# A change to a kernel

A Trainium2 kernel in raw Bass. Each change is traced through the code before it is run; then its result is given, and at the end why.

## The inputs

From the reference program:

~~~python
D_MODEL = 1024
BATCH = 1
SEQ = 512
DEPTH = 1
HEAD_DIM = 64
FOX_HEADS = 8
SWA_Q_HEADS = 8
SWA_KV_HEADS = 2
SWA_GROUP = SWA_Q_HEADS // SWA_KV_HEADS
WINDOW = 128
Q_BLOCK = 128
D_FF = 2816
ROPE_THETA = 10000.0
RMS_EPS = 1e-6
FOX_WIDTH = FOX_HEADS * HEAD_DIM
SWA_Q_WIDTH = SWA_Q_HEADS * HEAD_DIM
SWA_KV_WIDTH = SWA_KV_HEADS * HEAD_DIM
IN_SPLIT_SIZES = (FOX_WIDTH, FOX_WIDTH, FOX_WIDTH, FOX_HEADS, SWA_Q_WIDTH, SWA_KV_WIDTH, SWA_KV_WIDTH, D_MODEL, D_MODEL)
IN_COLS = sum(IN_SPLIT_SIZES)
kernel_name = "hybrid_fox_swa_sink_macaron"
_drawn_inputs = setup_inputs
def setup_inputs(seed: int = 0) -> dict:
    key = jax.random.key(seed)
    ks = jax.random.split(key, 20)
    f32 = jnp.float32
    def dense(k, fan_in, fan_out):
        return jax.random.normal(k, (DEPTH, fan_in, fan_out), f32) * fan_in ** -0.5
    def gain(k):
        return 1.0 + 0.05 * jax.random.normal(k, (DEPTH, D_MODEL), f32)
    return {
        "x": jax.random.normal(ks[0], (BATCH, SEQ, D_MODEL), f32),
        "ffn1_pre_g": gain(ks[1]),
        "ffn1_post_g": gain(ks[2]),
        "ffn1_w_gate": dense(ks[3], D_MODEL, D_FF),
        "ffn1_w_up": dense(ks[4], D_MODEL, D_FF),
        "ffn1_w_down": dense(ks[5], D_FF, D_MODEL),
        "mix_pre_g": gain(ks[6]),
        "mix_post_g": gain(ks[7]),
        "w_in": dense(ks[8], D_MODEL, IN_COLS),
        "fox_forget_bias": 1.0 + 3.0 * jax.random.uniform(ks[9], (DEPTH, FOX_HEADS), f32),
        "swa_sinks": 0.5 * jax.random.normal(ks[10], (DEPTH, SWA_Q_HEADS), f32),
        "w_branch_fox": dense(ks[11], FOX_WIDTH, D_MODEL),
        "w_branch_swa": dense(ks[12], SWA_Q_WIDTH, D_MODEL),
        "w_out": dense(ks[13], D_MODEL, D_MODEL),
        "ffn2_pre_g": gain(ks[14]),
        "ffn2_post_g": gain(ks[15]),
        "ffn2_w_gate": dense(ks[16], D_MODEL, D_FF),
        "ffn2_w_up": dense(ks[17], D_MODEL, D_FF),
        "ffn2_w_down": dense(ks[18], D_FF, D_MODEL),
    }
def setup_inputs(seed=0):
    import zlib
    import numpy as np
    out = dict(_drawn_inputs(seed))
    spreads = {}
    factors = {'swa_sinks': 8.0, 'ffn2_post_g': 3.62}
    for name, (base, spread) in spreads.items():
        noise = np.random.default_rng([zlib.crc32(name.encode()), seed]).standard_normal(out[name].shape)
        drawn = base * np.exp(spread * noise) if base else spread * noise
        out[name] = __import__('jax').numpy.asarray(drawn.astype(out[name].dtype))
    for name, factor in factors.items():
        out[name] = (out[name] * factor).astype(out[name].dtype)
    return out
~~~

## The kernel

This version passes the check below. Parts that the changes do not touch are left out, as marked.

~~~python
from contextlib import ExitStack
import numpy as np
import concourse.bass as bass
from concourse import mybir
F32 = mybir.dt.float32
F32R = mybir.dt.float32r
ACT = mybir.ActivationFunctionType
ALU = mybir.AluOpType
AX = mybir.AxisListType
P = 128
D = 1024
S = 512
F = 2816
DH = 64
HEADS = 8
KD = D // P
KF = F // P
TB = S // P
EPS = 1e-6
SCALE = DH ** -0.5
MASKED = -(2.0 ** 126)
DVE_TILES = 6
RING = 4
UNIT = 8 * P
DOWN_PARTS = (6, 5, 6, 5)
DOWN_FROM = (0, 6, 11, 17)
X_PARTS = ((0,), (1,), (2, 3), (4, 5), (6, 7))
# ... lines 28 to 34 stand in the diff
MIX_UNITS = OUT + KD
# ... lines 36 to 41 stand in the diff
            return ctx.enter_context(nc.sbuf_tensor(name, shape, dt))
        def sem(name):
            return ctx.enter_context(nc.semaphore(name))
        xs_hi = sb("xs_hi", [P, KD, S], F32R)
        xs_lo_at = -(-nc.sbuf_base // 32) * 32
        xs_lo = sb("xs_lo", [P, KD, S], F32R)
        h_hi = sb("h_hi", [P, KF, S], F32R)
        h_lo = sb("h_lo", [P, KF, S], F32R)
# ... lines 50 to 54 left out
        cum_r = sb("cum_r", [P, S], F32R)
        x = sb("x", [P, KD, S])
        raw = sb("raw", [P, RING, UNIT])
        tmp = sb("tmp", [P, 4, S])
        gate_b = sb("gate_b", [P, KD, S])
        rsb = sb("rsb", [P, S])
# ... lines 61 to 67 left out
        rs = sb("rs", [P, TB])
# ... lines 69 to 73 left out
        y = nc.alloc_sbuf_tensor_at("y", [P, KD, S], F32, offset=xs_lo_at)
        ps = ctx.enter_context(nc.psum_tensor("ps", [P, 8, S], F32))
# ... lines 76 to 79 left out
        v_hi = h_hi[:, T_V:T_V + 5, :].rearrange("p a b -> p (a b)").rearrange("p (t c) -> p t c", t=TB)
        v_lo = h_lo[:, T_V:T_V + 5, :].rearrange("p a b -> p (a b)").rearrange("p (t c) -> p t c", t=TB)
        pt_hi, pt_lo = h_hi[:, T_PT:T_PT + 4, :], h_lo[:, T_PT:T_PT + 4, :]
# ... lines 83 to 87 left out
        w_lo_made = sem("w_lo_made")
        w_used = sem("w_used")
# ... lines 90 to 95 left out
        pre = [{n: sem(f"pre{i}_{n}") for n in ("hi", "lo", "sq", "acc", "ss", "ms", "rs", "diag", "bc", "rsb")}
               for i in range(3)]
        post = [{n: sem(f"post{i}_{n}") for n in ("sq", "acc", "ss", "ms", "rs", "diag", "bc", "t", "x")}
                for i in range(3)]
        ffn = [{n: sem(f"ffn{i}_{n}") for n in ("scaled", "silu", "prod", "hi", "lo", "evac")} for i in range(2)]
        proj_evac = sem("proj_evac")
# ... lines 102 to 104 left out
        v_hi_made = sem("v_hi_made")
        rope_scaled = sem("rope_scaled")
        rope_parts = sem("rope_parts")
        fgate = sem("fgate")
        fgate_act = sem("fgate_act")
        fox = {n: sem(f"fox_{n}") for n in ("score", "max", "exp", "rec", "norm", "tr", "pth", "ptl", "pv", "oh", "ol")}
        swa = {n: sem(f"swa_{n}") for n in ("score", "rawmax", "max", "exp", "sum", "rec", "norm", "tr", "pth", "ptl",
                                            "pv", "oh")}
        mix_evac = sem("mix_evac")
# ... lines 114 to 129 left out
        def _(sp):
            def load(u0, i, src, elems):
                if not (isinstance(i, int) and u0 + RING * i < RING):
                    sp.wait_ge(w_lo_made, RING * i + (u0 - RING + 1))
# ... lines 134 to 186 left out
        def _(pe):
            def product(o, st, mv, first=False, last=False):
                nc.tensor.matmul(o, st[0], mv[0], start=first, stop=False, skip_group_check=True)
                nc.tensor.matmul(o, st[0], mv[1], start=False, stop=False, skip_group_check=True)
                return nc.tensor.matmul(o, st[1], mv[0], start=False, stop=last, skip_group_check=True)
            def wblock(u0, k, width=P):
                s = u0 % RING
                return w_hi[:, s, k * width:(k + 1) * width], w_lo[:, s, k * width:(k + 1) * width]
            def xtile(k, a=0, b=S):
                return xs_hi[:, k, a:b], xs_lo[:, k, a:b]
            def htile(k, a=0, b=S):
                return h_hi[:, k, a:b], h_lo[:, k, a:b]
# ... lines 199 to 214 left out
            def broadcast_factor(n, bank):
                pe.wait_ge(n["diag"], 1)
                nc.tensor.matmul(ps[:, bank, :], ones[:, :], tmp[:, 3, :], start=True, stop=True).then_inc(n["bc"], 1)
            def first_group(base, n, width):
                for k in range(KD // 2):
                    pe.wait_ge(n["lo"], k + 1)
                    for j in range(width):
                        if k == 0:
                            pe.wait_ge(w_lo_made, base + j + 1)
                        product(ps[:, j, :], wblock(base + j, k), xtile(k), first=(k == 0))
                for j in range(width):
# ... lines 226 to 229 left out
                    last.then_inc(w_used, 1)
            def project(u0, i, bank):
                pe.wait_ge(w_lo_made, RING * i + (u0 + 1))
                for k in range(KD):
                    last = product(ps[:, bank, :], wblock(u0, k), xtile(k), first=(k == 0), last=(k == KD - 1))
                last.then_inc(w_used, 1)
# ... lines 236 to 240 left out
            def run_ffn(base, f, npre, npost):
# ... lines 242 to 260 left out
                with pe.Fori(0, KD // 2) as i:
                    for j in range(2):
                        pe.wait_ge(f["evac"], 2 * i + (KF - 1 + j))
                        for c in range(4):
                            u0 = base + GATE_UP_UNITS + 4 * j + c
                            pe.wait_ge(w_lo_made, 8 * i + (u0 + 1))
# ... lines 267 to 270 left out
                            last.then_inc(w_used, 1)
                post_norm(npost)
            def gate_half(v, half):
                u0 = MIX + GATES + v
                if half == 0:
                    pe.wait_ge(w_lo_made, u0 + 1)
                    if v:
                        pe.wait_ge(gate_evac, v)
                for k in range(4 * half, 4 * half + 4):
                    last = product(ps[:, 7, :], wblock(u0, k), xtile(k), first=(k == 0), last=(k == KD - 1))
                if half:
                    last.then_inc(w_used, 1)
            def fox_masks(h):
                for b in range(TB):
                    if h:
                        pe.wait_ge(fox["exp"], 4 * (h - 1) + b + 1)
                    nc.tensor.matmul(ps[:, b, b * P:(b + 1) * P], ident_r[:, :], mask_r[:, 1, :],
                                     start=True, stop=False, skip_group_check=True)
            def fox_scores(h, blocks):
                r = DH * (h % 2)
                q, k = T_QA + h // 2, T_KA + h // 2
                for b in blocks:
# ... lines 293 to 296 left out
                    product(o, (h_hi[r:r + DH, q, b * P:n], h_lo[r:r + DH, q, b * P:n]),
                            (h_hi[r:r + DH, k, 0:n], h_lo[r:r + DH, k, 0:n]), last=True).then_inc(fox["score"], 1)
            def fox_transpose(h, blocks):
                for b in blocks:
                    pe.wait_ge(fox["norm"], 4 * h + b + 1)
                    if 4 * h + b >= 2:
                        pe.wait_ge(fox["ptl"], 4 * h + b - 1)
# ... lines 304 to 306 left out
                    last.then_inc(fox["tr"], 1)
            def fox_values(h):
                pe.wait_ge(fox["ptl"], 4 * (h + 1))
                if h:
                    pe.wait_ge(fox["ol"], h)
                c = P * (h // 2)
                for j in range(TB):
                    last = product(ps[:, 6, j * P:S], (v_hi[:, j, c:c + P], v_lo[:, j, c:c + P]),
                                   (pt_hi[:, j, j * P:S], pt_lo[:, j, j * P:S]), first=(j == 0), last=(j == TB - 1))
                last.then_inc(fox["pv"], 1)
            def swa_scores(h):
                r = DH * (h % 2)
                q = T_QB + h // 2
                if h == 0:
                    pe.wait_ge(fox["exp"], 4 * HEADS)
                elif h >= 2:
# ... lines 323 to 334 left out
                for b in range(TB):
                    k0, k1 = max(0, b - 1) * P, (b + 1) * P
                    last = product(place(b)[:, 2 * P - (k1 - k0):2 * P],
                                   (h_hi[r:r + DH, q, b * P:k1], h_lo[r:r + DH, q, b * P:k1]),
                                   (h_hi[r:r + DH, T_KB, k0:k1], h_lo[r:r + DH, T_KB, k0:k1]), last=True)
                last.then_inc(swa["score"], 1)
            def swa_transpose(h):
                pe.wait_ge(swa["norm"], h + 1)
                if h == 0:
                    pe.wait_ge(fox["ptl"], 4 * HEADS)
# ... lines 345 to 353 left out
            def swa_values(h):
                pe.wait_ge(swa["ptl"], 2 * (h + 1))
                if h == 0:
                    pe.wait_ge(fox["ol"], HEADS)
                else:
                    pe.wait_ge(mix_evac, h)
                c = P * (HEADS // 2)
                for j in range(TB):
                    n = min(2 * P, S - j * P)
                    last = product(ps[:, 6, j * P:j * P + n], (v_hi[:, j, c:c + P], v_lo[:, j, c:c + P]),
# ... lines 364 to 369 stand in the diff
                sum_squares(npre)
                project(MIX + K_A, 0, 4)
                broadcast_factor(npre, 7)
                project(MIX + K_A + 1, 0, 5)
                for t in (2, 3):
# ... lines 375 to 394 stand in the diff
                    for k in range(KD):
# ... lines 396 to 409 stand in the diff
                        fox_masks(h + 1)
                        fox_scores(h + 1, (0, 1))
                        fox_transpose(h, (2,))
                        fox_scores(h + 1, (2,))
                        fox_transpose(h, (3,))
                        fox_scores(h + 1, (3,))
# ... lines 416 to 449 stand in the diff
                        u0 = MIX + OUT + j
                        pe.wait_ge(w_lo_made, 4 * i + (u0 + 1))
                        pe.wait_ge(merged_lo, KD - 1)
                        for k in range(KD):
                            if k == KD - 1:
                                pe.wait_ge(merged_lo, KD)
                            last = product(ps[:, j % 2, :], wblock(u0, k), htile(T_MERGED + k),
                                           first=(k == 0), last=(k == KD - 1))
                        last.then_inc(w_used, 1)
# ... lines 459 to 464 left out
        def _(act):
            def split_hi(u0, i=0, elems=UNIT):
                s, n = loads_of(u0)
                act.wait_ge(w_loaded[s], 16 * i + n)
                if not (isinstance(i, int) and u0 + RING * i < RING):
                    act.wait_ge(w_used, RING * i + (u0 - RING + 1))
                nc.scalar.activation(w_hi[:, s, 0:elems], raw[:, s, 0:elems], ACT.Copy).then_inc(w_hi_made, 1)
            def copy_factor(n):
                act.wait_ge(n["bc"], 1)
                nc.scalar.activation(rsb[:, :], ps[:, 7, :], ACT.Copy).then_inc(n["rsb"], 1)
            def high_input(k, n, g):
                nc.scalar.activation(xs_hi[:, k, :], x[:, k, :], ACT.Copy, scale=gain[:, g, k:k + 1]).then_inc(n["hi"], 1)
# ... lines 477 to 480 left out
            def result_tile(d0, i, bank, n, g, used, evac, unit=None, at=0, elems=UNIT):
                d = i + d0
                act.wait_ge(w_used, used)
                act.wait_ge(n["acc"], d + 1)
                nc.scalar.activation(sq[:, d0 % 2, :], ps[:, bank, :], ACT.Square).then_inc(n["sq"], 1)
                if unit is not None:
                    split_hi(unit, at, elems)
                nc.scalar.activation(y[:, bass.ds(d, 1), :].rearrange("p a b -> p (a b)"), ps[:, bank, :], ACT.Copy,
                                     scale=gain[:, g, bass.ds(d, 1)]).then_inc(evac, 1)
# ... lines 490 to 494 left out
            def run_ffn(base, f, npre, npost, gpost, nnext, gnext, next_base):
                for j in range(4):
                    split_hi(base + 4 + j)
                copy_factor(npre)
                def activate(t, i=0):
# ... lines 500 to 502 left out
                    nc.scalar.activation(h_hi[:, bass.ds(i + t, 1), :].rearrange("p a b -> p (a b)"), tmp[:, 2, :],
                                         ACT.Copy).then_inc(f["hi"], 1)
                activate(0)
                activate(1)
                def tile(t, i):
                    for j in range(2):
                        split_hi(base + 2 * t + 4 + j, i)
                    activate(t, 2 * i)
                with act.Fori(0, (KF - 4) // 2) as i:
                    tile(2, i)
                    tile(3, i)
                for t in (KF - 2, KF - 1):
                    for j in range(2):
                        c = 2 * (t - KF + 2) + j
                        split_hi(base + GATE_UP_UNITS + c, 0, DOWN_PARTS[c] * P)
                    activate(t)
                def down(d0, i, sizes, u0):
                    used = 4 * i + (base + GATE_UP_UNITS + 4 * d0 + 4)
                    for c in range(3):
                        split_hi(u0 + c, i, sizes[c] * P)
                    result_tile(d0, i, d0 % 2, npost, gpost, used, f["evac"], u0 + 3, i, sizes[3] * P)
                u0 = base + GATE_UP_UNITS + 4
                with act.Fori(0, (KD - 2) // 2) as i:
# ... lines 526 to 534 left out
            def high_part(n, dst):
                if n < 8:
                    act.wait_ge(proj_evac, n + 1)
                else:
                    act.wait_ge(proj_val, n - 7)
                nc.scalar.activation(dst, tmp[:, 2 + n % 2, :], ACT.Copy).then_inc(proj_hi, 1)
            def fox_exp(h, blocks):
                for b in blocks:
                    act.wait_ge(fox["max"], 4 * h + b + 1)
                    if h:
                        act.wait_ge(fox["tr"], 4 * (h - 1) + b + 1)
                    n = (b + 1) * P
                    nc.scalar.activation(tmp[:, b, 0:n], ps[:, b, 0:n], ACT.Exp, bias=negmax[:, 0, b:b + 1],
                                         accum_out=rowsum[:, 0, b:b + 1]).then_inc(fox["exp"], 1)
            def swa_exp(h):
# ... lines 550 to 552 left out
                if h == 0:
                    act.wait_ge(fox["tr"], 4 * HEADS)
                elif h >= 2:
# ... lines 556 to 561 left out
            def run_mixer():
                for j in range(4):
                    split_hi(MIX + 4 + j)
                copy_factor(pre[1])
                for t in range(4):
                    high_part(t, h_hi[:, T_QA + t, :])
                for t in range(4):
                    split_hi(MIX + K_A + t + 4)
                    high_part(4 + t, h_hi[:, T_KA + t, :])
                split_hi(MIX + FG + 4)
                act.wait_ge(fgate, 3)
                nc.scalar.activation(tmp[0:HEADS, 1, :], tmp[0:HEADS, 1, :], ACT.Exp).then_inc(fgate_act, 1)
                act.wait_ge(fgate_act, 1)
                nc.scalar.activation(tmp[0:HEADS, 1, :], tmp[0:HEADS, 1, :], ACT.Ln, bias=1.0).then_inc(fgate_act, 1)
                act.wait_ge(fgate, 4)
# ... lines 577 to 592 stand in the diff
                                         scale=rs[:, t:t + 1]).then_inc(v_hi_made, 1)
                def fox_high(h, blocks):
                    for b in blocks:
                        act.wait_ge(fox["tr"], 4 * h + b + 1)
                        if b == 0 and h:
                            act.wait_ge(fox["pv"], h)
# ... lines 599 to 604 stand in the diff
                        fox_high(h, (0, 1))
                        fox_exp(h + 1, (0, 1))
                        fox_high(h, (2,))
                        fox_exp(h + 1, (2,))
                        fox_high(h, (3,))
                        fox_exp(h + 1, (3,))
# ... lines 611 to 617 stand in the diff
                                         ACT.Copy).then_inc(fox["oh"], 1)
                for h in range(HEADS):
                    for g, n in ((0, 512), (1, 384)):
                        act.wait_ge(swa["tr"], 2 * h + g + 1)
                        if g == 0 and h >= 2:
                            act.wait_ge(swa["pv"], h - 1)
                        if g == 0 and h < 2:
                            act.wait_ge(fox["pv"], HEADS)
                        nc.scalar.activation(ptb_hi[:, h % 2, 512 * g:512 * g + n], ps[:, 4 + g, 0:n],
# ... lines 627 to 638 stand in the diff
                        at = bass.ds(4 * i + j, 1)
                        for g in (x, gate_b):
                            v = g[:, at, :].rearrange("p a b -> p (a b)")
                            last = nc.scalar.activation(v, v, ACT.Sigmoid)
                        last.then_inc(gate_sig, 1)
                        split_hi(MIX + BRANCH + j + 4, i)
                        act.wait_ge(merged_val, 4 * i + (j + 1))
                        nc.scalar.activation(
                            h_hi[:, bass.ds(4 * i + (T_MERGED + j), 1), :].rearrange("p a b -> p (a b)"),
                            tmp[:, 2, :], ACT.Copy).then_inc(merged_hi, 1)
                with act.Fori(0, KD // 4) as i:
                    for j in range(4):
                        u0 = MIX + OUT + j
                        result_tile(j, 4 * i, j % 2, post[1], 3, 4 * i + (u0 + 1), mix_evac, u0 + 4, i)
                next_input(post[1], pre[2], 4)
            act.wait_ge(fills_made, 1)
            nc.scalar.activation(half[:, :], ones[:, 0:TB], ACT.Copy, scale=-0.5).then_inc(half_made, 1)
            act.wait_ge(gain_loaded, 16)
            for j, part in enumerate(X_PARTS):
# ... lines 658 to 660 left out
                if j == 0:
                    split_hi(FFN1)
                    split_hi(FFN1 + 1)
                for k in part:
                    square_input(k, pre[0])
            split_hi(FFN1 + 2)
            split_hi(FFN1 + 3)
            act.wait_ge(small_loaded, 64)
            nc.scalar.activation(ident_r[:, :], cst[:, 0:P], ACT.Copy)
            nc.scalar.activation(pick_r[:, :], cst[:, 4 * P:4 * P + HEADS], ACT.Copy)
            nc.scalar.activation(mask_r[:, :, :], cst[:, P:4 * P].rearrange("p (a b) -> p a b", a=3),
                                 ACT.Copy).then_inc(consts_split, 1)
# ... lines 673 to 676 left out
            nc.scalar.activation(rsb[:, :], ps[:, 7, :], ACT.Copy).then_inc(last_factor, 1)
        @block.vector
        def _(dve):
            def split_lo(u0, i=0, elems=UNIT):
                s = u0 % RING
                dve.wait_ge(w_hi_made, RING * i + (u0 + 1))
                nc.vector.tensor_tensor(w_lo[:, s, 0:elems], raw[:, s, 0:elems], w_hi[:, s, 0:elems].bitcast(F32),
                                        ALU.subtract).then_inc(w_lo_made, 1)
# ... lines 685 to 688 left out
            def mean_squares(n, bank, c):
                dve.wait_ge(n["ss"], 1)
                nc.vector.tensor_scalar(ms[:, :], ps[:, bank, 0:TB], c ** -2 / D, c ** -2 * EPS,
                                        ALU.mult, ALU.add).then_inc(n["ms"], 1)
            def diagonal(n):
                dve.wait_ge(n["rs"], 1)
                nc.vector.tensor_tensor(tmp[:, 3, :].rearrange("p (t q) -> p t q", t=TB),
                                        ident.unsqueeze(1).to_broadcast([P, TB, P]),
                                        rs[:, :].unsqueeze(2).to_broadcast([P, TB, P]), ALU.mult).then_inc(n["diag"], 1)
            def residual(n, evac, evacs, nnext, g, tiles):
                def scale(k):
# ... lines 700 to 707 left out
                scale(0)
                add(0)
                scale(1)
# ... lines 711 to 720 left out
            def run_ffn(base, f, npre, npost, nnext, gnext, next_base):
                nc.vector.memset(acc_post, 0.0).then_inc(npost["acc"], 1)
                for j in range(4):
                    split_lo(base + 4 + j)
# ... lines 725 to 727 left out
                def evacuate(t, i, bank):
                    dve.wait_ge(w_used, 2 * i + (base + 2 * t + 2))
                    nc.vector.tensor_tensor(tmp[:, 0, :], ps[:, bank, :], rsb[:, :], ALU.mult).then_inc(f["scaled"], 1)
                    nc.vector.tensor_tensor(tmp[:, 1, :], ps[:, bank + 1, :], rsb[:, :], ALU.mult).then_inc(f["evac"], 1)
# ... lines 732 to 735 left out
                    nc.vector.tensor_tensor(h_lo[:, bass.ds(i + t, 1), :].rearrange("p a b -> p (a b)"), tmp[:, 2, :],
                                            h_hi[:, bass.ds(i + t, 1), :].rearrange("p a b -> p (a b)").bitcast(F32),
# ... lines 738 to 740 left out
                def tile(t, i, bank):
                    for j in range(2):
                        split_lo(base + 2 * t + 4 + j, i)
                    evacuate(t, 2 * i, bank)
                tile(2, 0, 4)
                tile(3, 0, 2)
                with dve.Fori(0, (KF - 6) // 2) as i:
                    tile(4, i, 0)
                    tile(5, i, 2)
                for t in (KF - 2, KF - 1):
                    for j in range(2):
                        c = 2 * (t - KF + 2) + j
                        split_lo(base + GATE_UP_UNITS + c, 0, DOWN_PARTS[c] * P)
# ... lines 754 to 759 left out
                def down(d0, i, sizes, u0):
                    for c in range(3):
                        split_lo(u0 + c, i, sizes[c] * P)
                    add_tile(d0, i)
                    split_lo(u0 + 3, i, sizes[3] * P)
                u0 = base + GATE_UP_UNITS + 4
                with dve.Fori(0, (KD - 2) // 2) as i:
# ... lines 767 to 769 left out
                if nnext is not None:
                    for c in range(RING - 1):
                        split_lo(next_base + c)
                mean_squares(npost, 2, 0.5)
                if nnext is not None:
                    split_lo(next_base + RING - 1)
                diagonal(npost)
                residual(npost, f["evac"], KF + KD, nnext, gnext, KD if nnext is not None else DVE_TILES)
            def scaled_tile(n, bank, scale, u):
                dve.wait_ge(w_used, MIX + u + 1)
                nc.vector.scalar_tensor_tensor(tmp[:, 2 + n % 2, :], ps[:, bank, :], scale, rsb[:, :], ALU.mult,
                                               ALU.mult).then_inc(proj_evac, 1)
            def low_part(n, dst_hi, dst_lo):
                dve.wait_ge(proj_hi, n + 1)
                nc.vector.tensor_tensor(dst_lo, tmp[:, 2 + n % 2, :], dst_hi.bitcast(F32), ALU.subtract).then_inc(proj_lo, 1)
            def roped_tile(n, bank, scale, u):
                dve.wait_ge(w_used, MIX + u + 1)
                nc.vector.scalar_tensor_tensor(tmp[:, 0, :], ps[:, bank, :], scale, cos, ALU.mult, ALU.mult)
                for a in range(4):
                    r, o = 32 * a, 32 * (a ^ 1)
# ... lines 790 to 796 stand in the diff
                    dve.wait_ge(fox["score"], 4 * h + b + 1)
                    nc.vector.tensor_reduce(negmax[:, 0, b:b + 1], ps[:, b, 0:(b + 1) * P], AX.X, ALU.max,
                                            negate=True).then_inc(fox["max"], 1)
            def fox_recip(h, blocks):
                for b in blocks:
                    dve.wait_ge(fox["exp"], 4 * h + b + 1)
                    nc.vector.reciprocal(recip[:, 0, b:b + 1], rowsum[:, 0, b:b + 1]).then_inc(fox["rec"], 1)
# ... lines 804 to 818 left out
            def run_mixer():
                npre = pre[1]
                for j in range(4):
                    split_lo(MIX + 4 + j)
# ... lines 823 to 825 left out
                for n in range(4):
                    scaled_tile(n, n, SCALE, Q_A + n)
                    low_part(n, h_hi[:, T_QA + n, :], h_lo[:, T_QA + n, :])
                nc.vector.tensor_tensor(cos, cos, rsb[:, :], ALU.mult)
                nc.vector.tensor_tensor(sin, sin, rsb[:, :], ALU.mult).then_inc(rope_scaled, 1)
                for t in range(4):
                    n = 4 + t
                    split_lo(MIX + K_A + t + 4)
                    scaled_tile(n, (4, 5, 0, 1)[t], 1.0, K_A + t)
                    low_part(n, h_hi[:, T_KA + t, :], h_lo[:, T_KA + t, :])
                split_lo(MIX + FG + 4)
                dve.wait_ge(w_used, MIX + FG + 1)
                z, a, zero = tmp[0:HEADS, 0, :], tmp[0:HEADS, 1, :], tmp[0:HEADS, 2, :]
                nc.vector.memset(zero, 0.0)
                nc.vector.tensor_tensor(z, ps[0:HEADS, 6, :], rsb[0:HEADS, :], ALU.mult).then_inc(proj_evac, 1)
                dve.wait_ge(proj_evac, 9)
                nc.vector.tensor_scalar(z, z, fbias[:, 0:1], None, ALU.add).then_inc(fgate, 2)
                dve.wait_ge(fgate, 2)
                nc.vector.scalar_tensor_tensor(a, z, -1.0, z, ALU.mult, ALU.min).then_inc(fgate, 1)
                dve.wait_ge(fgate_act, 2)
                nc.vector.scalar_tensor_tensor(a, z, 0.0, a, ALU.min, ALU.subtract).then_inc(rope_parts, 1)
                dve.wait_ge(rope_parts, 1)
                nc.vector.tensor_tensor_scan(z, a, zero, 0.0, ALU.add, ALU.add).then_inc(fgate, 1)
                dve.wait_ge(fgate_act, 4)
                for r in (0, DH):
# ... lines 851 to 871 stand in the diff
                    last = nc.vector.scalar_tensor_tensor(v_lo[:, t, S:S + P], ps[:, 3, t * P:(t + 1) * P],
                                                          rs[:, t:t + 1], v_hi[:, t, S:S + P].bitcast(F32),
                                                          ALU.mult, ALU.subtract)
                last.then_inc(proj_evac, 1)
                def fox_low(h, blocks):
                    for b in blocks:
                        dve.wait_ge(fox["pth"], 4 * h + b + 1)
                        nc.vector.tensor_tensor(pt_lo[:, 0:b + 1, b * P:(b + 1) * P],
                                                ps[:, 4 + b % 2, 0:(b + 1) * P].rearrange("p (j q) -> p j q", q=P),
                                                pt_hi[:, 0:b + 1, b * P:(b + 1) * P].bitcast(F32),
                                                ALU.subtract).then_inc(fox["ptl"], 1)
                def gate_out(v):
                    dve.wait_ge(w_used, MIX + GATES + v + 1)
# ... lines 885 to 894 stand in the diff
                        fox_recip(h + 1, (0, 1))
                        fox_low(h, (2,))
                        fox_max(h + 1, (2,))
                        fox_low(h, (3,))
                        fox_max(h + 1, (3,))
                        fox_recip(h + 1, (2, 3))
                    else:
# ... lines 902 to 916 stand in the diff
                        nc.vector.tensor_tensor(ptb_lo[:, h % 2, 512 * g:512 * g + n], ps[:, 4 + g, 0:n],
                                                ptb_hi[:, h % 2, 512 * g:512 * g + n].bitcast(F32),
# ... lines 919 to 932 stand in the diff
                        dve.wait_ge(w_used, 4 * i + (MIX + BRANCH + j + 1))
                        dve.wait_ge(gate_sig, 4 * i + (j + 1))
                        at = bass.ds(4 * i + j, 1)
                        nc.vector.tensor_tensor(tmp[:, 0, :], ps[:, b, :], x[:, at, :].rearrange("p a b -> p (a b)"),
                                                ALU.mult).then_inc(branch_parts, 1)
                        nc.vector.tensor_tensor(tmp[:, 1, :], ps[:, b + 1, :],
                                                gate_b[:, at, :].rearrange("p a b -> p (a b)"),
                                                ALU.mult).then_inc(mix_evac, 1)
                        dve.wait_ge(mix_evac, 4 * i + (HEADS + j + 1))
                        nc.vector.tensor_tensor(tmp[:, 2, :], tmp[:, 0, :], tmp[:, 1, :], ALU.add).then_inc(merged_val, 1)
                        split_lo(MIX + BRANCH + j + 4, i)
                        dve.wait_ge(merged_hi, 4 * i + (j + 1))
                        at = bass.ds(4 * i + (T_MERGED + j), 1)
                        nc.vector.tensor_tensor(h_lo[:, at, :].rearrange("p a b -> p (a b)"), tmp[:, 2, :],
                                                h_hi[:, at, :].rearrange("p a b -> p (a b)").bitcast(F32),
                                                ALU.subtract).then_inc(merged_lo, 1)
                nc.vector.memset(acc_post, 0.0).then_inc(post[1]["acc"], 1)
                for j in range(KD):
                    if j < KD - 1:
# ... lines 952 to 954 left out
                        split_lo(MIX + OUT + j + 4)
                mean_squares(post[1], 2, 1.0)
                split_lo(FFN2 + RING - 1)
                diagonal(post[1])
                residual(post[1], mix_evac, HEADS + 2 * KD, pre[2], 4, KD)
            nc.vector.memset(ones[:, :], 1.0).then_inc(fills_made, 1)
            nc.vector.memset(cum_r[:, :].bitcast(F32), 0.0).then_inc(fills_made, 1)
            for k in range(KD):
                low_input(k, pre[0], 0)
                if k == 0:
                    split_lo(FFN1)
                    split_lo(FFN1 + 1)
            split_lo(FFN1 + 2)
            split_lo(FFN1 + 3)
# ... lines 969 to 974 left out
        def _(pool):
# ... lines 976 to 988 left out
            def power(n):
                pool.wait_ge(n["ms"], 1)
                nc.gpsimd.tensor_tensor(rs[:, :], ms[:, :], half[:, :], ALU.pow).then_inc(n["rs"], 1)
# ... lines 992 to 997 left out
            for h in range(HEADS):
                for b in range(TB):
                    pool.wait_ge(fox["rec"], 4 * h + b + 1)
                    n = (b + 1) * P
                    nc.gpsimd.tensor_scalar(tmp[:, b, 0:n], tmp[:, b, 0:n], recip[:, 0, b:b + 1], None,
                                            ALU.mult).then_inc(fox["norm"], 1)
# ... lines 1004 to 1013 left out
def tiles(w, rows):
    return w.reshape(rows, P, -1, P).transpose(2, 1, 0, 3).reshape(-1, P, rows * P)
def kernel(**inputs):
    import concourse.bacc as _bacc
    from concourse.bass_utils import run_bass_kernel_spmd as _run
    a = {k: np.asarray(v) for k, v in inputs.items()}
    def gate_up(n):
        g, u = tiles(a[f"ffn{n}_w_gate"][0], KD), tiles(a[f"ffn{n}_w_up"][0], KD)
        return np.ascontiguousarray(np.stack([g, u], axis=1).reshape(-1, P, UNIT))
    w_in = a["w_in"][0]
    fox = HEADS * DH
    cuts = np.cumsum([0, fox, fox, fox, HEADS, fox, P, P, D, D])
    q_a, k_a, v_a, f_a, q_b, k_b, v_b, gate_a, gate_b = (w_in[:, s:e] for s, e in zip(cuts[:-1], cuts[1:]))
    order = np.arange(HEADS).reshape(2, HEADS // 2).T.reshape(-1)
    q_b = q_b.reshape(D, HEADS, DH)[:, order].reshape(D, fox)
    w_swa = a["w_branch_swa"][0].reshape(HEADS, DH, D)[order].reshape(fox, D)
    f_wide = w_in[:, cuts[3]:cuts[3] + P]
# ... lines 1031 to 1038 stand in the diff
    i = np.arange(P)
    before = np.where(i[None, :] > i[:, None], 0.0, MASKED)
    same = np.where(i[None, :] <= i[:, None], 0.0, MASKED)
    pick = ((i[:, None] % 32 == np.arange(HEADS)[None, :]) & (i[:, None] % DH < 40)).astype(np.float32)
    consts = np.concatenate([np.eye(P), before, same, np.full((P, P), MASKED), pick], axis=1).astype(np.float32)
    inv = (np.float32(1.0) / np.float32(10000.0) ** (np.arange(0, DH, 2, dtype=np.float32) / np.float32(DH)))
    ang = (np.arange(S, dtype=np.float32)[:, None] * inv.astype(np.float32)[None, :]).T
    cos, sin = np.cos(ang), np.sin(ang)
    rope = np.stack([np.tile(cos, (4, 1)), np.tile(np.concatenate([sin, -sin]), (2, 1))], axis=1).astype(np.float32)
    arrays = {
        "x_in": a["x"][0].T.reshape(KD, P, S).transpose(1, 0, 2),
        "gu1": gate_up(1), "dn1": tiles(a["ffn1_w_down"][0], KF), "mixw": mixw,
        "gu2": gate_up(2), "dn2": tiles(a["ffn2_w_down"][0], KF), "gains": gains, "sinks": sinks,
        "forget_bias": a["fox_forget_bias"][0].reshape(HEADS, 1), "consts": consts, "rope": rope,
    }
    arrays = {k: np.ascontiguousarray(v) for k, v in arrays.items()}
    nc = _bacc.Bacc("TRN2", target_bir_lowering=False, num_devices=1, dynamic_dma_scratch_size=1024)
    args = [nc.dram_tensor(k, v.shape, F32, kind="ExternalInput").ap() for k, v in arrays.items()]
    x_kept = nc.dram_tensor("x_kept", (P, KD, S), F32).ap()
    out = nc.dram_tensor("out", (P, KD, S), F32, kind="ExternalOutput").ap()
    build(nc, *args, x_kept, out)
    r = _run(nc, [arrays], core_ids=[0])
    got = np.asarray(r.results[0]["out"])
    return np.ascontiguousarray(got.transpose(1, 0, 2).reshape(D, S).T)[None]
~~~

## The check

Each version is built for the chip and then run in the instruction-level simulator with its race detector on. The run must end, and the outputs must be finite and agree with the reference within bounds. A version can fail by a data race, a semaphore race, a deadlock, NaN or inf, wrong values, a read of memory that it has not written, or a refusal by the build. The simulator fills memory that was never written with NaN and refuses most reads of bytes that still belong to an earlier tile.

## Change 1, to the kernel above

~~~diff
--- before.py
+++ after.py
@@ -28,7 +28,7 @@
 GATE_UP_UNITS = 2 * KF
 DOWN_UNITS = 4 * KD
 FFN_UNITS = GATE_UP_UNITS + DOWN_UNITS
-Q_A, K_A, FG, V_A, Q_B, K_B, V_B = 0, 4, 8, 9, 13, 17, 18
+Q_A, K_A, FG, Q_B, K_B, V_A, V_B = 0, 4, 8, 9, 13, 14, 18
 GATES = 19
 BRANCH = GATES + 2 * KD
 OUT = BRANCH + KD
@@ -36,6 +36,7 @@
 FFN1, MIX, FFN2 = 0, FFN_UNITS, FFN_UNITS + MIX_UNITS
 T_QA, T_QB, T_KA, T_KB, T_V, T_PT = 0, 4, 8, 12, 13, 18
 T_MERGED = 8
+V_BANKS = (4, 5, 6, 2)
 def build(nc, x_in, gu1, dn1, mixw, gu2, dn2, gains, sinks, forget_bias, consts, rope, x_kept, out):
     with ExitStack() as ctx:
         def sb(name, shape, dt=F32):
@@ -364,6 +365,20 @@
                                    (ptb_hi[:, h % 2, 256 * j:256 * j + n], ptb_lo[:, h % 2, 256 * j:256 * j + n]),
                                    first=(j == 0), last=(j == TB - 1))
                 last.then_inc(swa["pv"], 1)
+            def branch_a(d):
+                pe.wait_ge(w_lo_made, MIX + BRANCH + d + 1)
+                if d == 0:
+                    pe.wait_ge(fox["ol"], HEADS)
+                for k in range(4):
+                    product(ps[:, 2 * (d % 2), :], wblock(MIX + BRANCH + d, k), htile(T_QA + k),
+                            first=(k == 0), last=(k == 3))
+            def branch_b(d):
+                for k in range(4):
+                    if d == 0 and k == 3:
+                        pe.wait_ge(mix_evac, HEADS)
+                    last = product(ps[:, 2 * (d % 2) + 1, :], wblock(MIX + BRANCH + d, 4 + k), htile(T_QB + k),
+                                   first=(k == 0), last=(k == 3))
+                last.then_inc(w_used, 1)
             def run_mixer():
                 npre = pre[1]
                 first_group(MIX + Q_A, npre, 4)
@@ -375,20 +390,19 @@
                     pe.wait_ge(proj_evac, t - 1)
                     project(MIX + K_A + t, 0, t - 2)
                 project(MIX + FG, 0, 6)
-                pe.wait_ge(proj_evac, 6)
+                for t, (bank, n) in enumerate(((2, 3), (3, 4), (0, 7), (1, 8))):
+                    pe.wait_ge(proj_evac, n)
+                    project(MIX + Q_B + t, 0, bank)
+                project(MIX + K_B, 0, 7)
+                pe.wait_ge(proj_evac, 10)
                 for u in range(4):
                     pe.wait_ge(w_lo_made, MIX + V_A + u + 1)
                     for kk in range(2):
                         k = 2 * u + kk
                         for t in range(TB):
-                            last = product(ps[:, 2 + t, :], xtile(k, t * P, (t + 1) * P), wblock(MIX + V_A + u, kk, S),
-                                           first=(k == 0), last=(k == KD - 1))
+                            last = product(ps[:, V_BANKS[t], :], xtile(k, t * P, (t + 1) * P),
+                                           wblock(MIX + V_A + u, kk, S), first=(k == 0), last=(k == KD - 1))
                     last.then_inc(w_used, 1)
-                for t, (bank, n) in enumerate(((0, 7), (1, 8), (6, 9), (7, 9))):
-                    pe.wait_ge(proj_evac, n)
-                    project(MIX + Q_B + t, 0, bank)
-                pe.wait_ge(proj_evac, 10)
-                project(MIX + K_B, 0, 2)
                 pe.wait_ge(proj_evac, 11)
                 pe.wait_ge(w_lo_made, MIX + V_B + 1)
                 for t in range(TB):
@@ -396,14 +410,17 @@
                         last = product(ps[:, 3, t * P:(t + 1) * P], xtile(k, t * P, (t + 1) * P),
                                        wblock(MIX + V_B, k), first=(k == 0), last=(k == KD - 1))
                 last.then_inc(w_used, 1)
+                pe.wait_ge(proj_evac, 14)
+                gate_half(0, 0)
+                gate_half(0, 1)
                 pe.wait_ge(proj_evac, 19)
                 pe.wait_ge(proj_lo, 13)
                 pe.wait_ge(fgate, 5)
                 pe.wait_ge(consts_split, 1)
                 fox_masks(0)
                 fox_scores(0, range(TB))
-                gate_half(0, 0)
-                gate_half(0, 1)
+                gate_half(1, 0)
+                gate_half(1, 1)
                 for h in range(HEADS):
                     if h + 1 < HEADS:
                         fox_transpose(h, (0, 1))
@@ -416,34 +433,30 @@
                     else:
                         fox_transpose(h, range(TB))
                         swa_scores(0)
-                    gate_half(h + 1, 0)
+                    gate_half(h + 2, 0)
                     fox_values(h)
-                    gate_half(h + 1, 1)
+                    gate_half(h + 2, 1)
                 for h in range(HEADS):
                     if h + 1 < HEADS:
                         swa_scores(h + 1)
+                    else:
+                        branch_a(0)
                     swa_transpose(h)
-                    if h < HEADS - 1:
-                        gate_half(HEADS + h + 1, 0)
+                    if h < HEADS - 3:
+                        gate_half(HEADS + h + 2, 0)
+                        swa_values(h)
+                        gate_half(HEADS + h + 2, 1)
+                    elif h < HEADS - 1:
+                        gate_half(2 * HEADS - 1, h - (HEADS - 3))
+                        swa_values(h)
                     else:
-                        gate_half(2 * HEADS - 1, 1)
-                    swa_values(h)
-                    if h < HEADS - 2:
-                        gate_half(HEADS + h + 1, 1)
-                with pe.Fori(0, KD // 4) as i:
-                    for j in range(4):
-                        b = 2 * (j % 2)
-                        pe.wait_ge(mix_evac, 4 * i + (HEADS - 1 + j))
-                        u0 = MIX + BRANCH + j
-                        pe.wait_ge(w_lo_made, 4 * i + (u0 + 1))
-                        for k in range(4):
-                            product(ps[:, b, :], wblock(u0, k), htile(T_QA + k), first=(k == 0), last=(k == 3))
-                        for k in range(4):
-                            if k == 3:
-                                pe.wait_ge(mix_evac, HEADS)
-                            last = product(ps[:, b + 1, :], wblock(u0, 4 + k), htile(T_QB + k),
-                                           first=(k == 0), last=(k == 3))
-                        last.then_inc(w_used, 1)
+                        branch_a(1)
+                        swa_values(h)
+                for d in range(KD):
+                    if d >= 2:
+                        pe.wait_ge(mix_evac, HEADS + d - 1)
+                        branch_a(d)
+                    branch_b(d)
                 with pe.Fori(0, KD // 4) as i:
                     for j in range(4):
                         pe.wait_ge(mix_evac, 4 * i + (HEADS + KD - 1 + j))
@@ -577,16 +590,16 @@
                 for r in (0, DH):
                     nc.scalar.activation(cum_r[r:r + HEADS, :], tmp[0:HEADS, 0, :], ACT.Copy,
                                          scale=-1.0).then_inc(fgate_act, 1)
-                for u in range(4):
-                    split_hi(MIX + V_A + u + 4)
-                for t in range(TB):
-                    nc.scalar.activation(v_hi[:, t, 0:S], ps[:, 2 + t, :], ACT.Copy,
-                                         scale=rs[:, t:t + 1]).then_inc(v_hi_made, 1)
                 for t in range(4):
                     split_hi(MIX + Q_B + t + 4)
                     high_part(8 + t, h_hi[:, T_QB + t, :])
                 split_hi(MIX + K_B + 4)
                 high_part(12, h_hi[:, T_KB, :])
+                for u in range(4):
+                    split_hi(MIX + V_A + u + 4)
+                for t in range(TB):
+                    nc.scalar.activation(v_hi[:, t, 0:S], ps[:, V_BANKS[t], :], ACT.Copy,
+                                         scale=rs[:, t:t + 1]).then_inc(v_hi_made, 1)
                 split_hi(MIX + V_B + 4)
                 for t in range(TB):
                     nc.scalar.activation(v_hi[:, t, S:S + P], ps[:, 3, t * P:(t + 1) * P], ACT.Copy,
@@ -599,6 +612,7 @@
                         nc.scalar.activation(pt_hi[:, 0:b + 1, b * P:(b + 1) * P],
                                              ps[:, 4 + b % 2, 0:(b + 1) * P].rearrange("p (j q) -> p j q", q=P),
                                              ACT.Copy).then_inc(fox["pth"], 1)
+                split_hi(MIX + GATES + 4)
                 fox_exp(0, range(TB))
                 for h in range(HEADS):
                     if h + 1 < HEADS:
@@ -611,7 +625,7 @@
                     else:
                         fox_high(h, range(TB))
                         swa_exp(0)
-                    split_hi(MIX + GATES + h + 4)
+                    split_hi(MIX + GATES + h + 5)
                     act.wait_ge(fox["pv"], h + 1)
                     r = DH * (h % 2)
                     nc.scalar.activation(h_hi[r:r + DH, T_QA + h // 2, :], ps[r:r + DH, 6, :],
@@ -627,12 +641,12 @@
                                              ACT.Copy).then_inc(swa["pth"], 1)
                     if h + 1 < HEADS:
                         swa_exp(h + 1)
-                        split_hi(MIX + GATES + HEADS + h + 4)
+                    if h != HEADS - 2:
+                        split_hi(MIX + GATES + HEADS + min(h, HEADS - 2) + 5)
                     act.wait_ge(swa["pv"], h + 1)
                     r = DH * (h % 2)
                     nc.scalar.activation(h_hi[r:r + DH, T_QB + h // 2, :], ps[r:r + DH, 6, :],
                                          ACT.Copy).then_inc(swa["oh"], 1)
-                split_hi(MIX + BRANCH + 3)
                 act.wait_ge(gate_evac, 2 * KD)
                 with act.Fori(0, KD // 4) as i:
                     for j in range(4):
@@ -790,7 +804,7 @@
                     last = nc.vector.scalar_tensor_tensor(tmp[o:o + 32, 1, :], ps[r:r + 32, bank, :], scale,
                                                           sin[r:r + 32, :], ALU.mult, ALU.mult)
                 last.then_inc(proj_evac, 1)
-                dve.wait_ge(proj_evac, 14 + n - 8)
+                dve.wait_ge(proj_evac, n + 2)
                 nc.vector.tensor_tensor(tmp[:, 2 + n % 2, :], tmp[:, 0, :], tmp[:, 1, :], ALU.add).then_inc(proj_val, 1)
             def fox_max(h, blocks):
                 for b in blocks:
@@ -851,21 +865,22 @@
                     last = nc.vector.scalar_tensor_tensor(cum_r[r + 32:r + 32 + HEADS, :], z, -1.0,
                                                           cum_r[0:HEADS, :].bitcast(F32), ALU.mult, ALU.subtract)
                 last.then_inc(fgate, 1)
+                dve.wait_ge(rope_scaled, 1)
+                dve.wait_ge(fgate, 5)
+                for t in range(4):
+                    split_lo(MIX + Q_B + t + 4)
+                    roped_tile(8 + t, (2, 3, 0, 1)[t], SCALE, Q_B + t)
+                    low_part(8 + t, h_hi[:, T_QB + t, :], h_lo[:, T_QB + t, :])
+                split_lo(MIX + K_B + 4)
+                roped_tile(12, 7, 1.0, K_B)
+                low_part(12, h_hi[:, T_KB, :], h_lo[:, T_KB, :])
                 for u in range(4):
                     split_lo(MIX + V_A + u + 4)
                 for t in range(TB):
                     dve.wait_ge(v_hi_made, t + 1)
-                    nc.vector.scalar_tensor_tensor(v_lo[:, t, 0:S], ps[:, 2 + t, :], rs[:, t:t + 1],
+                    nc.vector.scalar_tensor_tensor(v_lo[:, t, 0:S], ps[:, V_BANKS[t], :], rs[:, t:t + 1],
                                                    v_hi[:, t, 0:S].bitcast(F32), ALU.mult,
                                                    ALU.subtract).then_inc(proj_evac, 1)
-                dve.wait_ge(rope_scaled, 1)
-                for t in range(4):
-                    split_lo(MIX + Q_B + t + 4)
-                    roped_tile(8 + t, (0, 1, 6, 7)[t], SCALE, Q_B + t)
-                    low_part(8 + t, h_hi[:, T_QB + t, :], h_lo[:, T_QB + t, :])
-                split_lo(MIX + K_B + 4)
-                roped_tile(12, 2, 1.0, K_B)
-                low_part(12, h_hi[:, T_KB, :], h_lo[:, T_KB, :])
                 split_lo(MIX + V_B + 4)
                 dve.wait_ge(v_hi_made, 2 * TB)
                 for t in range(TB):
@@ -885,10 +900,12 @@
                     nc.vector.tensor_tensor((x, gate_b)[v % 2][:, v // 2, :], ps[:, 7, :], rsb[:, :],
                                             ALU.mult).then_inc(gate_evac, 1)
                 dve.wait_ge(x_saved, 16)
+                gate_out(0)
+                split_lo(MIX + GATES + 4)
                 fox_max(0, range(TB))
                 fox_recip(0, range(TB))
                 for h in range(HEADS):
-                    gate_out(h)
+                    gate_out(h + 1)
                     if h + 1 < HEADS:
                         fox_low(h, (0, 1))
                         fox_max(h + 1, (0, 1))
@@ -902,15 +919,16 @@
                         fox_low(h, range(TB))
                         swa_max(0)
                         swa_recip(0)
-                    split_lo(MIX + GATES + h + 4)
+                    split_lo(MIX + GATES + h + 5)
                     dve.wait_ge(fox["oh"], h + 1)
                     r = DH * (h % 2)
                     nc.vector.tensor_tensor(h_lo[r:r + DH, T_QA + h // 2, :], ps[r:r + DH, 6, :],
                                             h_hi[r:r + DH, T_QA + h // 2, :].bitcast(F32),
                                             ALU.subtract).then_inc(fox["ol"], 1)
                 for h in range(HEADS):
-                    if h < HEADS - 1:
-                        gate_out(HEADS + h)
+                    if h != HEADS - 2:
+                        gate_out(HEADS + min(h, HEADS - 2) + 1)
+                    if h + 1 < HEADS:
                         swa_max(h + 1)
                     for g, n in ((0, 512), (1, 384)):
                         dve.wait_ge(swa["pth"], 2 * h + g + 1)
@@ -919,14 +937,13 @@
                                                 ALU.subtract).then_inc(swa["ptl"], 1)
                     if h + 1 < HEADS:
                         swa_recip(h + 1)
-                        split_lo(MIX + GATES + HEADS + h + 4)
+                    if h != HEADS - 2:
+                        split_lo(MIX + GATES + HEADS + min(h, HEADS - 2) + 5)
                     dve.wait_ge(swa["oh"], h + 1)
                     r = DH * (h % 2)
                     nc.vector.tensor_tensor(h_lo[r:r + DH, T_QB + h // 2, :], ps[r:r + DH, 6, :],
                                             h_hi[r:r + DH, T_QB + h // 2, :].bitcast(F32),
                                             ALU.subtract).then_inc(mix_evac, 1)
-                gate_out(2 * HEADS - 1)
-                split_lo(MIX + BRANCH + 3)
                 with dve.Fori(0, KD // 4) as i:
                     for j in range(4):
                         b = 2 * (j % 2)
@@ -1031,8 +1048,8 @@
     v_units = v_a.reshape(4, 2, P, fox).transpose(0, 2, 1, 3).reshape(4, P, UNIT)
     branch = np.concatenate([tiles(a["w_branch_fox"][0], 4), tiles(w_swa, 4)], axis=2)
     gates = np.stack([tiles(gate_a, KD), tiles(gate_b, KD)], axis=1).reshape(-1, P, UNIT)
-    mixw = np.concatenate([tiles(q_a, KD), tiles(k_a, KD), tiles(f_wide, KD), v_units, tiles(q_b, KD),
-                           tiles(k_b, KD), tiles(v_b, KD), gates, branch, tiles(a["w_out"][0], KD)], axis=0)
+    mixw = np.concatenate([tiles(q_a, KD), tiles(k_a, KD), tiles(f_wide, KD), tiles(q_b, KD), tiles(k_b, KD),
+                           v_units, tiles(v_b, KD), gates, branch, tiles(a["w_out"][0], KD)], axis=0)
     gains = np.stack([a[n][0].reshape(KD, P).T for n in ("ffn1_pre_g", "ffn1_post_g", "mix_pre_g", "mix_post_g",
                                                          "ffn2_pre_g", "ffn2_post_g")], axis=1)
     sinks = np.broadcast_to(a["swa_sinks"][0][order], (P, HEADS))
~~~

### Trace

1. Hunks in order.
- Units: Q_B 9-12, K_B 13, V_A 14-17, V_B 18. GATES 19, BRANCH 35, OUT 43 keep their values.
- `V_BANKS = (4, 5, 6, 2)`.
- PE: `branch_a`, `branch_b`, banks 0-3, no increment until `branch_b`.
- PE projections: Q_B to banks 2, 3, 0, 1, K_B to 7, V_A to V_BANKS, V_B in 3. Gate 0 goes before the scores.
- PE: gates run one earlier, gate 15 is split over swa h=5, 6, and the branch loop is unrolled.
- ACT: Q_B/K_B before V_A, and the gate splits shift by one.
- DVE: `proj_evac` wait `n + 2`, a new `fgate` wait, reordered evacuations, shifted `gate_out` and `split_lo`.
- Host: `mixw` order.

2. Is the host order the unit order? q_a 4, k_a 4, f_wide 1, q_b 4, k_b 1, v_units 4, v_b 1 give 0, 4, 8, 9, 13, 14, 18. This matches the constants. The SP load lines are left out.

3. Do the splits run once each and in order? Both engines make 4-7, 8-11, 12 (FG+4), 13-16 (Q_B), 17 (K_B), 18-21 (V_A), 22 (V_B), 23 (new), 24-31 (`GATES + h + 5`). In swa, h=0..5 gives 32-37, h=6 is skipped, h=7 gives 19+8+6+5 = 38. The branch loop starts at 39. There is no gap and no repeat, on ACT and DVE alike.

4. `proj_evac` values: Q_A 1-4, K_A 5-8, FG 9, Q_B 10-13, K_B 14, V_A 15-18, V_B 19. `roped_tile` waits `n + 2`: n=8 gives 10, n=12 gives 14, each its own increment. All of them come from DVE.

5. Are the projection banks free when PE writes them?
- Q_B: bank 2 waits 3 (Q_A tile 2), bank 3 waits 4, bank 0 waits 7 (K_A n=6), bank 1 waits 8 (n=7). All fit.
- K_B in bank 7: its last reader was `copy_factor`. The DVE tiles counted by `proj_evac` 8 use the rsb which that copy wrote, so the read is over.
- V_A waits 10: bank 4 freed at 5, bank 5 at 6, bank 6 (FG) at 9, bank 2 (Q_B 0) at 10. The last is exact.
- V_B in bank 3 waits 11, which is Q_B tile n=9.
- Gate 0 in bank 7 waits 14, K_B.
- Fox masks in banks 0-3 wait 19, after every V read.

6. Do ACT's reads of V see finished matmuls? `split_hi(21)` waits `w_used` for unit 17, the last V_A unit, just before the four copies. `split_hi(22)` waits for unit 18, V_B. Both precede the reads. DVE follows by `v_hi_made`.

7. Can the projection stage lock? Q_B units 9-12 were split by FG+4. K_B (13) needs `split_lo(13)`, which needs unit 9 used; that has happened. V_A waits `proj_evac` 10, from `roped_tile(8)`, which needs only unit 9. Unit 14 is split after `low_part(8)`, which needs ACT's `high_part(8)`, gated by `proj_val` 1. Unit 17 is split after `low_part(11)` and needs unit 13 used; PE did K_B before V_A. Units 18 and 19 need units 14 and 15 used. No cycle.

8. tmp reuse is now immediate: roped n=8 overwrites tmp[:, 0] and tmp[:, 1], where z and a lived. ACT reads z for cum_r until `fgate_act` 4, which DVE waited. DVE's own cum_r reads and the scan lie behind `dve.wait_ge(fgate, 5)`; the fgate sum 2+1+1+1 is 5. ACT's read of tmp[:, 2 + n % 2] ends before reuse two tiles later, by `proj_hi, n + 1` in `low_part`. `fox_exp(0)` writes tmp only after fox max, later on DVE than all of these. Closed.

9. Fox gates. `gate_out(0)` waits unit 19 used, issued by PE before the scores, so DVE can reach `fox_max(0)`. `gate_half(1, 0)` waits `gate_evac` 1. In trip h PE waits `gate_evac, h + 2`; DVE has run `gate_out(0..h+1)` by the top of trip h, the last needing gate h+1, used in PE trip h-1. h=0: gate 2, unit 21, split in the V stage. h=3: gate 5, unit 24, split by DVE in trip 0. h=7: gate 9, unit 28, split in trip 4. ACT `split_hi(24 + h)` needs unit 20+h, gate h+1, used. It stands before the `pv` wait, so `fox_values(h)` does not hold it back.
The x_saved wait stays after split 22 as before. A load of unit 26 needs only unit 22 split, so nothing new is placed ahead of that wait.

10. Swa gates. PE h=0..4 runs gates 10-14, gate 15 in halves at h=5 and 6. DVE `gate_out`: 9-14 at h=0..5, none at h=6, 15 at h=7; total 16, as ACT's `gate_evac, 2 * KD` asks. h=5: `gate_half(15, 0)` waits 15, given by `gate_out(14)`, whose gate PE finished at h=4. h=7: `gate_out(15)` waits unit 34, used at h=6. `split_hi(37)` at h=5 needs unit 33 (gate 14), used; `split_hi(38)` at h=7 needs unit 34, used. No cycle.

11. Does `branch_a(0)` overwrite scores still being read? It writes bank 0 before `swa_transpose(7)`, without a bank wait of its own. The swa bank choice, `place`, is left out. The printed structure (an extra wait at h == 0 and from h >= 2) fits two alternating bank pairs, 0/1 for even heads and 2/3 for odd. Then bank 0 held head 6; `swa_transpose(6)` waited `swa["norm"], 7`, after head 6's normalisation and so after its exp and max reads. Bank 2 held head 7; `branch_a(1)` follows `swa_transpose(7)`, which waits norm 8. Banks 1 and 3 are written later still. The order holds on that layout, whose lines are not printed.

12. Branch operands. `branch_a` reads T_QA, complete by `fox["ol"], HEADS`. `branch_b(0)` reads T_QB 0-2, heads 0-5; `swa_values(7)` already waited `mix_evac` 7. k=3 waits 8. Units 35, 36, 37 were split at swa h=3, 4, 5 and 38 at h=7. `w_used` rises only in `branch_b`, so 35 precedes 36 although `branch_a(1)` ran early.

13. Branch reuse. d=2 waits `mix_evac` 9, tile 0 read from banks 0/1; d=3 waits 10; d=7 waits 14, tile 5 from banks 2/3. d=4 needs unit 39, split in DVE trip j=0, needing unit 35 used by `branch_b(0)`. OUT's first wait, 15, is tile 6 out of bank 0. The merged tiles overwrite T_KA, T_KB and part of T_V only after a branch unit is used, and PE passes `swa_values(7)` before `branch_b(0)`; the Trainium skill's tensor engine page says matmuls complete in program order.

14. Accumulation: gates stay alone in bank 7 between halves, and branch a and b use separate banks, so no `start` clears another open group. The PSUM page's per-bank clearing rule is respected.

15. No fault emerges. The riskiest new access is `branch_a(0)` into bank 0, closed by `pe.wait_ge(swa["norm"], h + 1)` one head earlier, given the alternating pairs. The new order otherwise closes by exact counts, so the forecast is a pass, with the unprinted `place` as the residual doubt.

Verdict before the run: it passes the check (chance of passing: 88 in 100).

### Result

The version passed the check.

## Why change 1 passed

A near version failed with a data race:

~~~text
RaceCondition: Single-core race (core 0)
WRITE(tmp) without proper synchronization with prior op READ(tmp) which is DVE instruction #252, but this WRITE is only synchronized with DVE instructions through #250.
Prior Instruction I-5150 : DVE TensorScalarPtr out=[dt.float32r@cum_r_set+49152:[[512, 8], [1, 512]]] in=[dt.float32@tmp_set:[[2048, 8], [1, 512]], -1, dt.float32@cum_r_set:[[512, 8], [1, 512]]] op0=AluOpType.mult reverse0=False op1=AluOpType.subtract reverse1=False apply_transpose=False is_tensor_scalar_addr=False is_scalar_tensor_tensor=True is_tensor_tensor_scan=False negate_second_output=False  update:S[fgate]++1
[cut]
~~~

From that version to this one:

~~~diff
--- before.py
+++ after.py
@@ -867,4 +867,5 @@
                 last.then_inc(fgate, 1)
                 dve.wait_ge(rope_scaled, 1)
+                dve.wait_ge(fgate, 5)
                 for t in range(4):
                     split_lo(MIX + Q_B + t + 4)
~~~

The easiest place to break is `roped_tile(8, ...)`, now the first tile work after the forget gate. It writes `tmp[:, 0, :]`, whose first eight partitions are `z`. Both DVE writes to `cum_r[r + 32:r + 32 + HEADS, :]` read `z`, and only the second carries `last.then_inc(fgate, 1)`. The counts are 2 + 1 + 1 + 1, so `dve.wait_ge(fgate, 5)` waits for that second one.

The near version lacks only this line. Its message names the prior read as a DVE instruction that updates `fgate`, with output at cum_r_set+49152. At 512 per row that is partition 96, the r = DH pass. The reported write is cut off; it is likely the first `tmp` write of `roped_tile`.

In the old order Q_B's first unit was 13. PE waited for its `split_lo`, issued after the `cum_r` pair, and DVE then waited `w_used`. Q_B now begins at unit 9, split back in the K_A loop, so that `w_used` wait proves nothing about the pair.

The deciding rule comes from the message: on DVE, the checker wants a wait or an explicit drain covering the earlier same-engine read, and program order alone does not count.

The trace in hindsight. The forecast was right. Step 8 decided it: it saw that the roped tile reuses `z`'s bytes at once, and closed this with `dve.wait_ge(fgate, 5)`, counting 2+1+1+1. The near version confirms that this line is needed. Step 15 ranks `branch_a(0)` as the riskiest access, while the only failure shown lies at step 8's place. Step 11 rested on a guess at `place`, which is left out. Step 2 left the SP loads unseen. The pass settles both doubts for the simulator: no race on banks 0 to 3, and right values with the new unit order. It settles nothing about the chip.

To carry over. When weight units and projection stages are reordered, recheck which wait used to cover a scratch tile's last same-engine reader: a `w_used` wait covers it only if PE had by then waited, directly or through another engine, for an increment of that engine made on or after that reader, such as the awaited unit's split.
